# A change to a kernel

A Trainium2 kernel in Tile. Each change is traced through the code before it is run; then its result is given, and at the end why.

## The inputs

From the reference program:

~~~python
D_MODEL = 2048
BATCH = 1
SEQ = 256
DEPTH = 2
HEAD_DIM = 128
ROPE_THETA = 10000.0
NORM_EPS = 1e-6
NEG_INF = -1e30
BIG = 1e9
Q_BLOCK = 128
NSA_HEADS = 4
MLA_HEADS = 6
DIL_HEADS = 6
MIX_WIDTH = (NSA_HEADS + MLA_HEADS + DIL_HEADS) * HEAD_DIM
CMP_LEN = 32
CMP_STRIDE = 16
CMP_HIDDEN = 128
SLC_BLOCK = 64
SLC_TOPK = 16
NSA_WINDOW = 512
Q_LORA = 512
KV_LORA = 512
QK_NOPE = 128
QK_ROPE = 64
V_HEAD = 128
DIL_PATTERNS = ((128, 1), (512, 4), (2048, 16))
MEM_LEN = 256
XATTN_HEADS = 4
XATTN_DIM = XATTN_HEADS * HEAD_DIM
D_FF = 4 * D_MODEL
NSA_Q_W = NSA_HEADS * HEAD_DIM
NSA_KV_W = 6 * HEAD_DIM
NSA_GATE_W = 3 * NSA_HEADS
DIL_W = 3 * DIL_HEADS * HEAD_DIM
IN_SPLITS = (NSA_Q_W, NSA_KV_W, NSA_GATE_W, Q_LORA, KV_LORA, QK_ROPE, DIL_W)
D_IN = NSA_Q_W + NSA_KV_W + NSA_GATE_W + Q_LORA + KV_LORA + QK_ROPE + DIL_W
kernel_name = 'hybrid_nsa_mla_dilated_trunk'
_drawn_inputs = setup_inputs
def setup_inputs(seed: int = 0) -> dict:
    key = jax.random.key(seed)
    keys = list(jax.random.split(key, 32))
    it = iter(keys)
    def w(shape, fan_in):
        return jax.random.normal(next(it), shape, jnp.float32) * fan_in ** -0.5
    def gain(n):
        return 1.0 + 0.05 * jax.random.normal(next(it), (DEPTH, n), jnp.float32)
    x = jax.random.normal(next(it), (BATCH, SEQ, D_MODEL), jnp.float32)
    mem = jax.random.normal(next(it), (BATCH, MEM_LEN, D_MODEL), jnp.float32)
    offset = jax.random.randint(next(it), (BATCH, 1), 0, 4096, dtype=jnp.int32)
    positions = offset + jnp.arange(SEQ, dtype=jnp.int32)[None, :]
    return {
        'x': x,
        'mem': mem,
        'positions': positions,
        'g_mix_pre': gain(D_MODEL),
        'w_in': w((DEPTH, D_MODEL, D_IN), D_MODEL),
        'cmp_pos_emb': w((DEPTH, CMP_LEN, HEAD_DIM), 4),
        'w_cmp_k1': w((DEPTH, CMP_LEN * HEAD_DIM, CMP_HIDDEN), CMP_LEN * HEAD_DIM),
        'w_cmp_k2': w((DEPTH, CMP_HIDDEN, HEAD_DIM), CMP_HIDDEN),
        'w_cmp_v1': w((DEPTH, CMP_LEN * HEAD_DIM, CMP_HIDDEN), CMP_LEN * HEAD_DIM),
        'w_cmp_v2': w((DEPTH, CMP_HIDDEN, HEAD_DIM), CMP_HIDDEN),
        'g_q_lora': gain(Q_LORA),
        'g_kv_lora': gain(KV_LORA),
        'w_uq': w((DEPTH, Q_LORA, MLA_HEADS * (QK_NOPE + QK_ROPE)), Q_LORA),
        'w_ukv': w((DEPTH, KV_LORA, MLA_HEADS * (QK_NOPE + V_HEAD)), KV_LORA),
        'w_out': w((DEPTH, MIX_WIDTH, D_MODEL), MIX_WIDTH),
        'g_mix_post': gain(D_MODEL),
        'g_mem_pre': gain(D_MODEL),
        'g_mem_kv': gain(D_MODEL),
        'w_xq': w((DEPTH, D_MODEL, XATTN_DIM), D_MODEL),
        'w_xkv': w((DEPTH, D_MODEL, 2 * XATTN_DIM), D_MODEL),
        'w_xo': w((DEPTH, XATTN_DIM, D_MODEL), XATTN_DIM),
        'g_mem_post': gain(D_MODEL),
        'g_mlp_pre': gain(D_MODEL),
        'w_up': w((DEPTH, D_MODEL, D_FF), D_MODEL),
        'w_down': w((DEPTH, D_FF, D_MODEL), D_FF),
        'g_mlp_post': gain(D_MODEL),
    }
def setup_inputs(seed=0):
    import zlib
    import numpy as np
    out = dict(_drawn_inputs(seed))
    spreads = {}
    factors = {'g_q_lora': 3.583}
    for name, (base, spread) in spreads.items():
        noise = np.random.default_rng([zlib.crc32(name.encode()), seed]).standard_normal(out[name].shape)
        drawn = base * np.exp(spread * noise) if base else spread * noise
        out[name] = __import__('jax').numpy.asarray(drawn.astype(out[name].dtype))
    for name, factor in factors.items():
        out[name] = (out[name] * factor).astype(out[name].dtype)
    return out
~~~

## The kernel

This version passes the check below. Parts that the changes do not touch are left out, as marked.

~~~python
import heapq
import math
from contextlib import ExitStack
import numpy as np
import concourse.bass as bass
import concourse.tile as tile
from concourse import mybir
from concourse._compat import with_exitstack
from concourse.masks import make_identity
F32 = mybir.dt.float32
F32R = mybir.dt.float32r
I32 = mybir.dt.int32
AF = mybir.ActivationFunctionType
OP = mybir.AluOpType
AX = mybir.AxisListType
D = 2048
S = 256
DEPTH = 2
DFF = 8192
EPS = 1e-6
NEG = -1e30
SC = 128 ** -0.5
SC_MLA = 192 ** -0.5
NCMP = 15
C_Q, C_KV, C_CQ, C_CKV, C_KR, C_DQ, C_DK, C_DV = 0, 512, 1292, 1804, 2316, 2380, 3148, 3916
# ... lines 26 to 33 left out
    def dil(q0, k0):
        d = (q0 + p[:, None]) - (k0 + p[None, :])
        n = (d <= 128).astype(int) + (d % 4 == 0) + (d % 16 == 0)
        ok = (d >= 0) & (n > 0)
        return np.where(ok, np.log(np.maximum(n, 1)) / SC, NEG)
# ... lines 39 to 41 left out
    for tb in range(2):
# ... lines 43 to 48 left out
    def __init__(self, dmas, nk, n, gains, passes):
        self.dmas, self.nk, self.n, self.gains, self.left = dmas, nk, n, gains, passes
        self.h = self.l = self.raw = None
        self.pool = False
        self.done_at = None
class Panel:
    def __init__(self, units, n, kts):
        self.units, self.n, self.kts = units, n, kts
class Part:
    def __init__(self, gen, eng, part):
        self.gen, self.eng, self.part = gen, eng, part
    def __getattr__(self, name):
        f = getattr(self.eng, name)
        def call(*a, **k):
            r = f(*a, **k)
            self.gen.track(self.part, name, a, k)
            return r
        return call
class Core:
    def __init__(self, gen, nc):
        self.tensor = Part(gen, nc.tensor, "pe")
        self.scalar = Part(gen, nc.scalar, "act")
        self.vector = Part(gen, nc.vector, "dve")
        self.gpsimd = Part(gen, nc.gpsimd, "pool")
        self.sync = Part(gen, nc.sync, "dma")
AP = bass.AP
def blocks(ap):
    name = ap.tensor.name
    dims = list(ap.ap)
    o = ap.offset % dims[0][0] if dims[0][0] else ap.offset
    offs = [o]
    for step, num in dims[1:-1]:
        if step >= 64 and num > 1:
            offs = [x + step * i for x in offs for i in range(num)]
        else:
            dims[-1] = (dims[-1][0], dims[-1][1] + step * num // max(dims[-1][0], 1))
    last = (dims[-1][1] - 1) * dims[-1][0] if len(dims) > 1 else 0
    return {(name, b) for x in offs for b in range(x // 128, (x + last) // 128 + 1)}
class Gen:
    WBUF = 8
    RAW = 5
    AHEAD = 7
    LAG = 1.2
    TB = 45
    MARGIN = 0.3
    WARM = 7
    T_MORE = 30.0
    T_TAB = 30.0
    def __init__(self, ctx, tc, io):
        self.tc, self.nc, self.io = tc, Core(self, tc.nc), io
        self.clk = dict(pe=0.0, act=0.0, dve=0.0, pool=0.0, dma=0.0)
        self.rd, self.bank = {}, {}
# ... lines 101 to 103 left out
        self.ready = set()
        self.units = []
        self.nconv = self.ndma = self.ncur = 0
        self.const = ctx.enter_context(tc.tile_pool(name="const", bufs=1))
        self.rawp = ctx.enter_context(tc.tile_pool(name="raw", bufs=self.RAW))
        self.wp = ctx.enter_context(tc.tile_pool(name="w", bufs=self.WBUF))
        self.xp = ctx.enter_context(tc.tile_pool(name="xt", bufs=4))
        self.tp = ctx.enter_context(tc.tile_pool(name="t", bufs=self.TB))
        self.sp = ctx.enter_context(tc.tile_pool(name="s", bufs=40))
        self.pp = ctx.enter_context(tc.tile_pool(name="ps", bufs=8, space=bass.MemoryType.PSUM))
        ctx.enter_context(tc.manual_schedule())
    def tt(self, shape=(512,), dt=F32):
        self.seq += 1
        return self.tp.tile([128] + list(shape), dt, tag="t", name=f"t{self.seq}")
    def st(self, n=16):
        self.seq += 1
        return self.sp.tile([128, 16], F32, tag="s", name=f"s{self.seq}")
    def ps(self):
        self.seq += 1
        return self.pp.tile([128, 512], F32, tag="ps", name=f"p{self.seq}")
    @property
    def t(self):
        return self.clk["pe"]
    @t.setter
    def t(self, v):
        self.clk["pe"] = v
    def ready_at(self, *aps):
        return max((self.rd.get(b, 0.0) for ap in aps for b in blocks(ap)), default=0.0)
    def track(self, part, name, a, k):
# ... lines 133 to 173 left out
        for x in outs:
            for b in blocks(x):
                self.rd[b] = end + lat
    def spawn(self, gen, delay=0.0):
        self.seq += 1
        heapq.heappush(self.heap, (self.t + delay, self.seq, gen))
    def when(self, *aps):
        return max(0.0, self.ready_at(*aps) + self.MARGIN - self.t)
    def run_side(self):
        again = []
        while self.heap and self.heap[0][0] <= self.t:
            _, _, g = heapq.heappop(self.heap)
            try:
                d = next(g)
            except StopIteration:
                continue
            self.seq += 1
            again.append((self.t + d, self.seq, g))
        for a in again:
            heapq.heappush(self.heap, a)
    def tick(self):
        self.pump()
        self.run_side()
    def require(self, flag):
        n = 0
        while flag not in self.ready:
            self.t = max(self.t + 0.02, self.heap[0][0] if self.heap else 0.0)
            self.pump()
            self.run_side()
            n += 1
            assert n < 2000, flag
    def wait(self, *flags):
        while not all(f in self.ready for f in flags):
            yield 0.3
# ... lines 208 to 226 left out
    def load(self, u):
        self.seq += 1
        u.raw = self.rawp.tile([128, 2, 512], F32, tag="raw", name=f"r{self.seq}")
        if self.ndma >= self.RAW:
            self.dep = self.units[self.ndma - self.RAW].conv_at
        for sel, ap in u.dmas:
            self.nc.sync.dma_start(sel(u.raw), ap)
        self.dep = 0.0
    def convert(self, u):
        nc = self.nc
        self.seq += 1
        u.h = self.wp.tile([128, 2, 512], F32R, tag="wh", name=f"h{self.seq}")
        u.l = self.wp.tile([128, 2, 512], F32R, tag="wl", name=f"l{self.seq}")
# ... lines 240 to 259 left out
    def gain_col(self, i):
        return self.gT[:, i:i + 1]
# ... lines 262 to 274 left out
    def feed(self):
        while self.ndma < len(self.units) and self.ndma < self.nconv + self.RAW:
            self.load(self.units[self.ndma])
            self.ndma += 1
    def use(self, u):
        i = self.units.index(u, max(0, self.ncur - 16))
        self.ncur = max(self.ncur, i)
        while u.h is None:
            self.convert(self.units[self.nconv])
            self.nconv += 1
            self.feed()
        return u.h, u.l
    def drop(self, u):
        u.left -= 1
        if u.left == 0:
            u.done_at = self.t
            u.h = u.l = None
    def mm3(self, o, ah, al, bh, bl, first, last):
        mm = self.nc.tensor.matmul
        mm(o, ah, bh, start=first, stop=False, skip_group_check=True)
        mm(o, ah, bl, start=False, stop=False, skip_group_check=True)
        mm(o, al, bh, start=False, stop=last, skip_group_check=True)
    def gemm_a(self, panel, lhs, tbs=(0, 1), banks=None):
        n = panel.n
        if banks is None:
            banks = {tb: self.ps() for tb in tbs}
        total = sum(u.nk for u in panel.units)
        i = 0
        for u in panel.units:
            for tb in tbs:
                lhs(u.kt, tb)
            h, l = self.use(u)
            for k in range(u.nk):
                for tb in tbs:
                    xh, xl = lhs(u.kt + k, tb)
                    self.mm3(banks[tb][:, :n], xh, xl, h[:, k, :n], l[:, k, :n], i == 0, i == total - 1)
                i += 1
                if k == u.nk - 1:
                    self.drop(u)
                self.tick()
        return banks
# ... lines 316 to 336 left out
    def gemm_w(self, panel, nblk, mov, both):
# ... lines 338 to 355 left out
        return banks
    def part_mean(self, ssq, scale):
        nc = self.nc
        nc.vector.tensor_reduce(ssq[:, 4:5], ssq[:, 0:3], axis=AX.X, op=OP.add)
        nc.vector.tensor_scalar(ssq[:, 4:5], ssq[:, 4:5], scale, EPS, op0=OP.mult, op1=OP.add)
# ... lines 361 to 368 left out
        def vyy():
            if eng is None and n == 1:
                e.scalar_tensor_tensor(t, y, v, y, op0=OP.mult, op1=OP.mult)
            else:
                e.tensor_mul(t, y, y)
                e.tensor_mul(t, t, v)
# ... lines 375 to 387 left out
    def mean_eps(self, out, ssq, n):
        nc = self.nc
        if ssq.shape[-1] > 1:
            nc.vector.tensor_reduce(out, ssq, axis=AX.X, op=OP.add)
            nc.vector.tensor_scalar(out, out, 1.0 / n, EPS, op0=OP.mult, op1=OP.add)
        else:
            nc.vector.tensor_scalar(out, ssq, 1.0 / n, EPS, op0=OP.mult, op1=OP.add)
    def square_sum(self, src, out):
        self.nc.scalar.activation(self.junk[:, :src.shape[-1]], src, AF.Square, accum_out=out)
    def setup(self):
        nc, io = self.nc, self.io
        c = self.const
        self.cst = c.tile([128, K_END], F32, name="cst")
        graw, graw3 = self.tt()[:, :128], self.tt()[:, :128]
        graw2 = self.tt()[:, :128]
        self.gT = c.tile([128, 208], F32, name="gT")
        self.junk = c.tile([128, 512], F32, name="junk")
# ... lines 405 to 426 left out
        posi = c.tile([128, 4], I32, name="posi")
# ... lines 428 to 434 left out
        for tb in range(2):
            self.spawn(self.first_x(tb))
        def more():
            yield self.T_MORE
            yield self.when(graw2, graw3)
            b = self.ps()
            nc.tensor.transpose(b[:, 128:224], graw3[0:96, :], self.ident[0:96, 0:96])
            nc.scalar.activation(self.gT[:, 32:128], b[:, 128:224], AF.Copy)
            nc.tensor.transpose(b[:, :80], graw2[0:80, :], self.ident[0:80, 0:80])
            nc.scalar.activation(self.gT[:, 128:208], b[:, :80], AF.Copy)
            yield self.T_TAB
            self.tables()
        self.spawn(more())
    def g_index(self, which, l):
        return {"mix": 0, "mem": 32, "kv": 64, "mlp": 96}[which] + 16 * l
    def g_lora(self, which, l):
        return 128 + 64 + {"q": 0, "kv": 8}[which] + 4 * l
    def pos_emb(self, l):
        return self.gT[:, 128 + 32 * l:128 + 32 * l + 32]
    def tables(self):
        nc, c = self.nc, self.const
        posf = c.tile([128, 4], F32, name="posf")
# ... lines 457 to 460 left out
        W = 192
# ... lines 462 to 489 left out
        self.cos = c.tile([128, 3, 128], F32, name="cosd")
        self.sin = c.tile([128, 3, 128], F32, name="sind")
        self.cos_r = c.tile([128, 2, 64], F32, name="cosr")
        self.sin_r = c.tile([128, 2, 64], F32, name="sinr")
# ... lines 494 to 506 left out
    def new_xt(self):
        self.seq += 1
        self.XT = [self.xp.tile([128, 4, 2, 256], F32R, tag="xt", name=f"xt{self.seq}_{c}") for c in range(4)]
        self.rs = self.st()
        self.ep = self.seq
        return self.XT
    def xlhs(self, ep):
        XT = self.XT
        def f(kt, tb):
            self.require(("x", ep, kt // 4, tb))
            a = slice(tb * 128, tb * 128 + 128)
            return XT[kt // 4][:, kt % 4, 0, a], XT[kt // 4][:, kt % 4, 1, a]
        return f
    def xmov(self):
        XT = self.XT
        return lambda kt: (XT[kt // 4][:, kt % 4, 0, :], XT[kt // 4][:, kt % 4, 1, :])
    def xboth(self):
        XT = self.XT
        return lambda kt: XT[kt // 4][:, kt % 4, :, :]
    def x_transpose(self, XT, tb, c):
        b = self.ps()
        for j in range(4):
            self.nc.tensor.transpose(b[:, j * 128:j * 128 + 128], self.H[tb][c][:, j * 128:j * 128 + 128], self.ident)
        v = b.rearrange("p (k t) -> p k t", k=4)
        a = slice(tb * 128, tb * 128 + 128)
        self.nc.scalar.activation(XT[c][:, :, 0, a], v, AF.Copy)
        def low():
            self.nc.vector.tensor_sub(XT[c][:, :, 1, a], v, XT[c][:, :, 0, a].bitcast(F32))
        return low
    def h_rstd(self, tb, rs, ep):
        q = self.st()
        for c in range(4):
            self.square_sum(self.H[tb][c], q[:, c:c + 1])
        v = self.st()
        self.mean_eps(v[:, 0:1], q[:, 0:4], D)
        self.rsqrt(rs[:, tb:tb + 1], v[:, 0:1], self.nc.gpsimd)
        self.ready.add(("rs", ep, tb))
    def first_x(self, tb):
        XT, rs, ep = self.XT0
        for c in range(4):
            yield self.when(self.H[tb][c])
            low = self.x_transpose(XT, tb, c)
            low()
            self.ready.add(("x", ep, c, tb))
        self.h_rstd(tb, rs, ep)
    def chain(self, tb, yg, ssq, XT, rs, ep, r2=None, late=0.0):
        nc = self.nc
        v, s = self.st(), self.st()
        scale = 1.0 / D if r2 is None else r2[:, 2 + tb:3 + tb]
        nc.vector.scalar_tensor_tensor(v[:, 0:1], ssq[:, 3:4], scale, ssq[:, 4:5], op0=OP.mult, op1=OP.add)
        self.rsqrt(s[:, 0:1], v[:, 0:1], times=None if r2 is None else r2[:, tb:tb + 1])
        def upd(c):
            if c in self.UPD_POOL:
                nc.gpsimd.tensor_scalar(yg[c], yg[c], s[:, 0:1], None, op0=OP.mult)
                nc.gpsimd.tensor_add(self.H[tb][c], self.H[tb][c], yg[c])
                return
            nc.vector.scalar_tensor_tensor(self.H[tb][c], yg[c], s[:, 0:1], self.H[tb][c], op0=OP.mult, op1=OP.add)
# ... lines 564 to 584 left out
    def load_post(self, g, l):
        ts = []
        for c in range(4):
            t = self.tt()
            src = self.io[g][l:l + 1, c * 512:c * 512 + 512]
            self.nc.sync.dma_start(t, bass.AP(tensor=src.tensor, offset=src.offset, ap=[[0, 128], [1, 512]]))
            ts.append(t)
        return ts
    def y_evac(self, bank, g, ssq):
        y = self.tt()
        self.square_sum(bank, ssq)
        self.nc.vector.tensor_mul(y, bank, g)
        return y
    def rope(self, src, cos, sin, n, d, pr=slice(0, 128)):
        nc = self.nc
        hf = d // 2
        a, b = self.tt(), self.tt()
        av = a[:, :n * d].rearrange("p (h d) -> p h d", d=d)[pr]
        bv = b[:, :n * d].rearrange("p (h d) -> p h d", d=d)[pr]
        m = cos.shape[0]
        nc.vector.tensor_mul(av, src, cos[:, None, :].to_broadcast([m, n, d]))
        nc.vector.tensor_mul(bv[:, :, 0:hf], src[:, :, hf:d], sin[:, None, 0:hf].to_broadcast([m, n, hf]))
        nc.vector.tensor_mul(bv[:, :, hf:d], src[:, :, 0:hf], sin[:, None, hf:d].to_broadcast([m, n, hf]))
        nc.vector.tensor_add(av, av, bv)
        return a, av
    def transpose_group(self, srcs, parts=128):
        nc = self.nc
        b = self.ps()
        for j, s in enumerate(srcs):
            nc.tensor.transpose(b[:parts, j * 128:j * 128 + 128], s, self.ident)
        t = self.tt((4, 128))
        n = len(srcs) * 128
        nc.scalar.activation(t.rearrange("p a b -> p (a b)")[:parts, :n], b[:parts, :n], AF.Copy)
        return t
    def scores(self, terms, mask, scale, gate=None):
        nc = self.nc
        b = self.ps()
        for i, (qb, kb) in enumerate(((0, 0), (1, 0), (1, 1))):
            for j, (q, k) in enumerate(terms):
                nc.tensor.matmul(b[:, i * 128:i * 128 + 128], q(qb), k(kb), start=(j == 0), stop=(j == len(terms) - 1))
        e = self.tt()
        m = self.st()
        for qb, (a, z) in enumerate(((0, 128), (128, 384))):
            nc.vector.tensor_tensor_reduce(e[:, a:z], b[:, a:z], mask[:, a:z], op0=OP.add, op1=OP.max, scale=1.0,
                                           scalar=-3e38, accum_out=m[:, qb:qb + 1])
        nc.vector.tensor_scalar(m[:, 2:4], m[:, 0:2], -scale, None, op0=OP.mult)
        for qb, (a, z) in enumerate(((0, 128), (128, 384))):
            nc.scalar.activation(e[:, a:z], e[:, a:z], AF.Exp, scale=scale, bias=m[:, 2 + qb:3 + qb],
                                 accum_out=m[:, 4 + qb:5 + qb])
        nc.vector.reciprocal(m[:, 6:8], m[:, 4:6])
        if gate is not None:
            nc.vector.tensor_mul(m[:, 6:8], m[:, 6:8], gate)
        for qb, (a, z) in enumerate(((0, 128), (128, 384))):
            nc.vector.tensor_scalar(e[:, a:z], e[:, a:z], m[:, 6 + qb:7 + qb], None, op0=OP.mult)
        return e
    def probs_t(self, e):
        nc = self.nc
        b = self.ps()
        for i in range(3):
            nc.tensor.transpose(b[:, i * 128:i * 128 + 128], e[:, i * 128:i * 128 + 128], self.ident)
        p = self.tt()
        nc.scalar.activation(p[:, :384], b[:, :384], AF.Copy)
        return p
    def split_out(self, o, key):
        t = self.tt((2, 256), F32R)
        self.nc.scalar.activation(t[:, 0, :], o, AF.Copy)
        self.nc.vector.tensor_sub(t[:, 1, :], o, t[:, 0, :].bitcast(F32))
        self.OT[key] = t
        self.ready.add(("o", self.layer, key))
    def pv(self, o, p, v, first, last):
        mm = self.nc.tensor.matmul
        mm(o, v(0), p[:, 0:256], start=first, stop=False)
        mm(o[:, 128:256], v(1), p[:, 256:384], start=False, stop=last)
    def head(self, key, terms, v, mask, scale, lane):
        e = self.scores(terms, mask, scale)
        yield self.when(e)
        p = self.probs_t(e)
        yield self.when(p)
        o = self.ps()[:, :256]
        self.pv(o, p, v, True, True)
        self.split_out(o, key)
        yield 0.3
    def lane(self, gens):
        for g in gens:
            yield from g
    def plan_layer(self, l):
        io, P = self.io, {}
        w = io["w_in"][l]
        gm = self.g_index("mix", l)
        pl = lambda c0, n, passes=1: self.plan(w, 0, 16, c0, n, gain=gm, passes=passes)
        P["cq"] = pl(C_CQ, 512, 2 if l else 1)
        P["ckv"] = pl(C_CKV, 512)
        P["krq"] = pl(C_KR, 448)
        if l == 0:
            for m in range(DEPTH):
# ... lines 680 to 683 left out
        def strided(off, width, cnt, step):
            def f(v):
                out = []
                for k in range(2):
                    src = v[:, k, off - off % step:off - off % step + cnt * step] \
                        .rearrange("p (h d) -> p h d", d=step)[:, :, off % step:off % step + width]
                    sel = lambda t, k=k: t[:, k, :cnt * width].rearrange("p (h d) -> p h d", d=width)
                    out.append((sel, src))
                return out
            return f
# ... lines 694 to 697 left out
        for i in range(3):
            P["ukv", i] = self.plan(io["w_ukv"][l], 0, 4, 512 * i, 512, gain=gk)
        P["kc"] = pl(C_KV, 384)
        P["vs"] = pl(C_KV + 384, 396)
        us = []
        for r in range(0, 32, 4):
            d = []
            for j, nm in enumerate(("w_cmp_k1", "w_cmp_v1")):
                src = io[nm][l][r * 128:(r + 4) * 128, :].rearrange("(r p) n -> p r n", p=128)
                d.append((lambda t, j=j: t.rearrange("p a b -> p (a b)").rearrange("p (r j n) -> p r j n", j=2, n=128)[:, :, j, :], src))
            u = Unit(d, 2, 512, None, 1)
            u.kt = r
# ... lines 710 to 736 left out
    UPD_POOL = (3,)
    ON_POOL = (5,)
    XO_POOL = (1, 3, 5)
    def proj_evac(self, bank, n, tb, rs, ep):
        self.require(("rs", ep, tb))
        t = self.tt()
        self.nc.scalar.activation(t[:, :n], bank[:, :n], AF.Copy, scale=rs[:, tb:tb + 1])
        return t
# ... lines 745 to 764 left out
    def split_tiles(self):
        return [[self.tt((2, 256), F32R) for _ in range(2)] for _ in range(2)]
# ... lines 767 to 770 left out
        for tb in range(2):
# ... lines 772 to 774 left out
        for tb in range(2):
# ... lines 776 to 781 left out
        for tb in range(2):
# ... lines 783 to 800 left out
    def cross_kv(self, P):
        nc = self.nc
        self.KV = []
        def mov(kt):
            self.require(("mem", kt // 2))
            h, lo = self.MT[kt // 2]
            return h[:, kt % 2, :], lo[:, kt % 2, :]
        def lhs(kt, tb):
            h, lo = self.MT[kt // 2]
            a = slice(tb * 128, tb * 128 + 128)
            return h[:, kt % 2, a], lo[:, kt % 2, a]
        for m in range(DEPTH):
            banks = self.gemm_b(P["xk", m], 4, mov)
            K = []
# ... lines 815 to 819 left out
            V = []
# ... lines 821 to 826 left out
    def mixer(self, l, P):
        nc = self.nc
        self.layer = l
        ep, rs = self.ep, self.rs
        lhs = self.xlhs(ep)
        self.OT = {}
        caus = self.cst[:, K_CAUS:K_CAUS + 384]
        dilm = self.cst[:, K_DIL:K_DIL + 384]
        L = {}
        cqT = self.split_tiles()
        b = {} if l else self.gemm_a(P["cq"], lhs)
        for tb in range(2):
            if l:
                b = self.gemm_a(P["cq"], lhs, (tb,))
            def cq_task(b=b, tb=tb):
                yield from self.wait(("rs", ep, tb))
                t = self.proj_evac(b[tb], 512, tb, rs, ep)
                yield from self.lora_norm(t, tb, "cq", cqT)
# ... lines 845 to 849 left out
        for tb in range(2):
# ... lines 851 to 853 left out
        krq = [self.proj_evac(b[tb], 448, tb, rs, ep) for tb in range(2)]
        qd0 = {}
        kpe = self.tt((2, 128))
        def krq_task():
            yield from self.wait("tables")
            for tb in range(2):
                a, av = self.rope(krq[tb][:, 64:448].rearrange("p (h d) -> p h d", d=128), self.cos[:, tb, :],
# ... lines 861 to 874 left out
        def low_lhs(T, name):
            def f(kt, tb):
                self.require((name, l, tb))
                a = slice(tb * 128, tb * 128 + 128)
                return T[0][kt // 2][:, kt % 2, a], T[1][kt // 2][:, kt % 2, a]
            return f
        def low_mov(T, name):
            def f(kt):
                self.require((name, l, 0))
                self.require((name, l, 1))
                return T[0][kt // 2][:, kt % 2, :], T[1][kt // 2][:, kt % 2, :]
            return f
        b = self.gemm_a(P["uqp"], low_lhs(cqT, "cq"))
        qpe = {}
        qp_raw = []
        for tb in range(2):
# ... lines 891 to 893 left out
        def qpe_task():
            yield from self.wait("tables")
            for tb in range(2):
                a, av = self.rope(qp_raw[tb][:, :384].rearrange("p (h d) -> p h d", d=64), self.cos_r[:, tb, :],
                                  self.sin_r[:, tb, :], 6, 64)
                yield self.when(a)
                qpe[tb] = self.transpose_group([a[:, j * 128:j * 128 + 128] for j in range(3)])
                yield 0.3
            self.ready.add(("qpe", l))
        self.spawn(qpe_task())
        qn, kn, vm = [], [], []
        def pair_evac(b, n):
            t = self.tt((2, 256))
            nc.scalar.activation(t.rearrange("p a b -> p (a b)")[:, :n], b[:, :n], AF.Copy)
            return t
        for i in range(2):
            b = self.gemm_b(P["uqn%d" % i], 3, low_mov(cqT, "cq"))
            qn.append(pair_evac(b[0], 512))
            qn.append(pair_evac(b[1], 256))
        qn_of = {0: (0, 0), 1: (0, 1), 2: (1, 0), 3: (2, 0), 4: (2, 1), 5: (3, 0)}
        cqT = None
        mv, lh = low_mov(ckT, "ckv"), low_lhs(ckT, "ckv")
        for i in range(3):
            pn = P["ukv", i]
            bk, bv = self.ps(), self.ps()
            for u in pn.units:
                h, lo = self.use(u)
                for k in range(2):
# ... lines 922 to 924 left out
                    for j in range(2):
                        o = bk[:, j * 256:j * 256 + 256]
                        c = slice(j * 256, j * 256 + 128)
                        nc.tensor.matmul(o, h[:, k, c], xh, start=f and j == 0, stop=False, skip_group_check=True)
                        nc.tensor.matmul(o, h[:, k, c], xl, start=False, stop=False, skip_group_check=True)
                        nc.tensor.matmul(o, lo[:, k, c], xh, start=False, stop=z and j == 1, skip_group_check=True)
                    for tb in range(2):
                        sh, sl = lh(kt, tb)
                        hv = h[:, k, :].rearrange("p (j e d) -> p j e d", j=2, e=2)[:, :, 1, :]
                        lv = lo[:, k, :].rearrange("p (j e d) -> p j e d", j=2, e=2)[:, :, 1, :]
                        o = bv[:, tb * 256:tb * 256 + 256].rearrange("p (j d) -> p j d", j=2)
                        self.mm3(o, sh, sl, hv, lv, f and tb == 0, z and tb == 1)
                    if k == 1:
                        self.drop(u)
                    self.tick()
            kn.append(pair_evac(bk, 512))
            vm.append(pair_evac(bv, 512))
            self.ready.add(("ukv", l, i))
        ckT = None
        def mla_head(hd):
            yield from self.wait(("ukv", l, hd // 2), ("qpe", l), ("krq", l))
            qt, qi = qn_of[hd]
            yield self.when(qn[qt], kn[hd // 2], qpe[0], qpe[1], kpe)
            hf = 64 * (hd % 2)
            tn = (lambda tb: qn[qt][:, qi, tb * 128:tb * 128 + 128],
                  lambda kb: kn[hd // 2][:, hd % 2, kb * 128:kb * 128 + 128])
            tp = (lambda tb: qpe[tb][hf:hf + 64, hd // 2, :], lambda kb: kpe[hf:hf + 64, kb, :])
            v = lambda kb: vm[hd // 2][:, kb, (hd % 2) * 128:(hd % 2) * 128 + 128]
            yield from self.head(4 + hd, [tn, tp], v, caus, SC_MLA, 0)
        self.spawn(self.lane([mla_head(h) for h in (0, 2, 4)]))
        self.spawn(self.lane([mla_head(h) for h in (1, 3, 5)]), 2.0)
        b = self.gemm_a(P["kc"], lhs)
        kc = [self.proj_evac(b[tb], 384, tb, rs, ep) for tb in range(2)]
        X = {}
        def cmp_task():
            yield self.when(*kc)
            bt = self.ps()
            for e in range(2):
                for tb in range(2):
                    nc.tensor.transpose(bt[:, e * 256 + tb * 128:e * 256 + tb * 128 + 128],
                                        kc[tb][:, e * 128:e * 128 + 128], self.ident)
            pe = self.pos_emb(l)
            for hf in range(2):
                x = self.tt((16, 32))
                if hf:
                    nc.vector.memset(x.rearrange("p r (e c) -> p r e c", e=2)[:, :, :, 15:16], 0.0)
                n = 15 if hf else 16
                for e in range(2):
                    src = bt[:, e * 256:e * 256 + 256].rearrange("p (c r) -> p r c", r=16)[:, :, hf:hf + n]
                    nc.vector.tensor_add(x[:, :, e * 16:e * 16 + n], src,
                                         pe[:, hf * 16:hf * 16 + 16][:, :, None].to_broadcast([128, 16, n]))
                xh, xl = self.tt((16, 32), F32R), self.tt((16, 32), F32R)
                nc.scalar.activation(xh, x, AF.Copy)
                nc.vector.tensor_sub(xl, x, xh.bitcast(F32))
                X[hf] = (xh, xl)
                yield 1.0
            self.ready.add(("cmpx", l))
        self.spawn(cmp_task())
        kT = {}
        b = self.gemm_a(P["vs"], lhs)
        vs = [self.proj_evac(b[tb], 396, tb, rs, ep) for tb in range(2)]
        gates = self.st()
        gates2 = self.st()
        gt = [gates, gates2]
        v_sw = vs
        def ks_task():
            yield from self.wait("tables")
            for tb in range(2):
                g = gt[tb][:, 0:12]
                nc.scalar.activation(g, vs[tb][:, 384:396], AF.Exp, scale=-1.0)
                nc.vector.tensor_scalar(g, g, 1.0, None, op0=OP.add)
                nc.vector.reciprocal(g, g)
# ... lines 997 to 1017 left out
        X = None
# ... lines 1019 to 1021 left out
        cm = {}
        def cmp2():
# ... lines 1024 to 1047 left out
            nc.scalar.activation(kk[0:15, 0:128], bk[0:15, 0:128], AF.Copy)
            yield from self.wait("tables")
            a, av = self.rope(kk[0:15, 0:128].rearrange("p (h d) -> p h d", d=128), self.cos[0:15, 2, :],
                              self.sin[0:15, 2, :], 1, 128, slice(0, 15))
# ... lines 1052 to 1060 left out
        nqT = {}
        pc = {}
        def nq_task():
            for tb in range(2):
                a, av = self.rope(nq[tb].rearrange("p (h d) -> p h d", d=128), self.cos[:, tb, :],
                                  self.sin[:, tb, :], 4, 128)
                yield self.when(a)
                nqT[tb] = self.transpose_group([a[:, j * 128:j * 128 + 128] for j in range(4)])
                yield 0.3
            self.ready.add(("nqT", l))
            yield from self.wait(("cmp", l))
            yield self.when(nqT[0], nqT[1], cm["k"], cm["v"])
            bs = self.ps()
            for tb in range(2):
                for j in range(4):
                    o = (tb * 4 + j) * 16
                    nc.tensor.matmul(bs[:, o:o + 15], nqT[tb][:, j, :], cm["k"], start=True, stop=True)
            e = self.tt((2, 256))
            ev = e[:, 0, 0:128].rearrange("p (g c) -> p g c", c=16)[:, :, 0:15]
            e4 = e[:, 0, 0:128].rearrange("p (t h c) -> p t h c", t=2, c=16)[:, :, :, 0:15]
            sv = bs[:, 0:128].rearrange("p (t h c) -> p t h c", t=2, c=16)[:, :, :, 0:15]
            pp = self.tt((2, 256))
            nc.vector.memset(pp[:, 0, :], 0.0)
            pv4 = pp[:, 0, :].rearrange("p (t h c) -> p t h c", t=2, c=32)[:, :, :, 0:15]
            pv3 = pp[:, 0, :].rearrange("p (g c) -> p g c", c=32)[:, :, 0:15]
            madd = self.cst[:, K_CADD:K_CADD + 32].rearrange("p (t c) -> p t c", t=2)[:, :, 0:15]
            m01 = self.cst[:, K_C01:K_C01 + 32].rearrange("p (t c) -> p t c", t=2)[:, :, 0:15]
            m = self.st()
            m2 = self.st()
            for tb in range(2):
                nc.vector.tensor_add(e4[:, tb], sv[:, tb], madd[:, tb, None, :].to_broadcast([128, 4, 15]))
            nc.vector.tensor_reduce(m[:, 0:8], ev, axis=AX.X, op=OP.max)
            nc.vector.tensor_sub(ev, ev, m[:, 0:8][:, :, None].to_broadcast([128, 8, 15]))
            nc.scalar.activation(ev, ev, AF.Exp, scale=SC)
            nc.vector.tensor_reduce(m[:, 8:16], ev, axis=AX.X, op=OP.add)
            nc.vector.reciprocal(m2[:, 0:8], m[:, 8:16])
            for tb in range(2):
                nc.vector.tensor_mul(m2[:, 4 * tb:4 * tb + 4], m2[:, 4 * tb:4 * tb + 4],
                                     gt[tb][:, 0:12].rearrange("p (h g) -> p h g", g=3)[:, :, 0])
                nc.vector.tensor_mul(e4[:, tb], e4[:, tb], m01[:, tb, None, :].to_broadcast([128, 4, 15]))
            nc.vector.tensor_mul(pv3, ev, m2[:, 0:8][:, :, None].to_broadcast([128, 8, 15]))
            yield self.when(pp)
            bt = self.ps()
            for tb in range(2):
                nc.tensor.transpose(bt[:, tb * 128:tb * 128 + 128], pp[:, 0, tb * 128:tb * 128 + 128], self.ident)
            nc.scalar.activation(pp[:, 1, :], bt[:, 0:256], AF.Copy)
            pc["t"] = pp[:, 1, :]
            self.ready.add(("pc", l))
        self.spawn(nq_task())
        def nsa_head(hd):
            yield from self.wait(("nqT", l), ("kT", l))
            gb = self.st()
            yield self.when(*[t[b] for t in (nqT, kT) for b in range(2)])
            for br in range(2):
                for tb in range(2):
                    nc.vector.tensor_copy(gb[:, 2 * br + tb:2 * br + tb + 1], gt[tb][:, 3 * hd + 1 + br:3 * hd + 2 + br])
            q = lambda tb: nqT[tb][:, hd, :]
            es = []
            for br in range(2):
                es.append(self.scores([(q, lambda kb, br=br: kT[kb][:, br, :])], caus, SC, gate=gb[:, 2 * br:2 * br + 2]))
                yield 1.0
            ps_ = []
            for br in range(2):
                yield self.when(es[br])
                ps_.append(self.probs_t(es[br]))
            yield from self.wait(("pc", l))
            yield self.when(ps_[0], ps_[1], pc["t"])
            o = self.ps()[:, :256]
            self.pv(o, ps_[0], lambda kb: vs[kb][:, 0:128], True, False)
            self.pv(o, ps_[1], lambda kb: vs[kb][:, 256:384], False, False)
            nc.tensor.matmul(o, cm["v"][32 * hd:32 * hd + 15, :], pc["t"][32 * hd:32 * hd + 15, :], start=False, stop=True)
            self.split_out(o, hd)
            yield 0.3
        self.spawn(self.lane([nsa_head(h) for h in (0, 2)]))
        self.spawn(self.lane([nsa_head(h) for h in (1, 3)]), 2.5)
        def rot_task(raw, out, flag):
            for tb in range(2):
                a, av = self.rope(raw[tb][:, :384].rearrange("p (h d) -> p h d", d=128), self.cos[:, tb, :],
                                  self.sin[:, tb, :], 3, 128)
                yield self.when(a)
                out[tb] = self.transpose_group([a[:, j * 128:j * 128 + 128] for j in range(3)])
                yield 0.3
            self.ready.add(flag)
        def dil_head(g, j, qT, kTd, v):
            yield from self.wait(("dq", l, g), ("dk", l, g), ("dv", l, g))
            yield self.when(*[t[b] for t in (qT, kTd, v) for b in range(2)])
            yield from self.head(10 + 3 * g + j, [(lambda tb: qT[tb][:, j, :], lambda kb: kTd[kb][:, j, :])],
                                 lambda kb: v[kb][:, j * 128:j * 128 + 128], dilm, SC, 0)
        qT = qd0
        self.ready.add(("dq", l, 0))
        for g in range(2):
            kTd, v = {}, {}
            if g:
                qT = {}
                b = self.gemm_a(P["dq1"], lhs)
                raw = [self.proj_evac(b[tb], 384, tb, rs, ep) for tb in range(2)]
                self.spawn(rot_task(raw, qT, ("dq", l, 1)))
            b = self.gemm_a(P["dk%d" % g], lhs)
            raw = [self.proj_evac(b[tb], 384, tb, rs, ep) for tb in range(2)]
            self.spawn(rot_task(raw, kTd, ("dk", l, g)))
            b = self.gemm_a(P["dv%d" % g], lhs)
            for tb in range(2):
                v[tb] = self.proj_evac(b[tb], 384, tb, rs, ep)
            self.ready.add(("dv", l, g))
            self.spawn(self.lane([dil_head(g, j, qT, kTd, v) for j in (0, 2)]))
            self.spawn(self.lane([dil_head(g, 1, qT, kTd, v)]), 2.0)
        raw = kTd = v = qT = None
        post = self.load_post("g_mix_post", l)
        def olhs(kt, tb):
            self.require(("o", l, kt))
            t = self.OT[kt]
            a = slice(tb * 128, tb * 128 + 128)
            return t[:, 0, a], t[:, 1, a]
        self.out_proj([P["wo", p] for p in range(4)], olhs, post)
        self.OT = None
    def out_proj(self, panels, lhs, post):
        ssq = [self.st(), self.st()]
        yg = [[None] * 4, [None] * 4]
        for p in range(3):
            b = self.gemm_a(panels[p], lhs)
            for tb in range(2):
                yg[tb][p] = self.y_evac(b[tb], post[p], ssq[tb][:, p:p + 1])
        XT = self.new_xt()
        for tb in range(2):
            self.part_mean(ssq[tb], 1.0 / D)
        for tb in range(2):
            b = self.gemm_a(panels[3], lhs, (tb,))
            yg[tb][3] = self.y_evac(b[tb], post[3], ssq[tb][:, 3:4])
            self.spawn(self.chain(tb, yg[tb], ssq[tb], XT, self.rs, self.ep))
            self.run_side()
    def xattn(self, l, P):
        nc = self.nc
        self.layer = l
        ep, rs = self.ep, self.rs
        lhs = self.xlhs(ep)
        K, V = self.KV[l]
        OH = [[self.tt((4, 128), F32R) for _ in range(2)] for _ in range(2)]
        def att(tb, bank):
            q = self.tt()
            nc.scalar.activation(q, bank, AF.Copy)
            yield self.when(q)
            qT = self.transpose_group([q[:, j * 128:j * 128 + 128] for j in range(4)])
            yield from self.wait(("rs", ep, tb))
            yield self.when(qT)
            sr = self.st()
            nc.vector.tensor_scalar(sr[:, 0:1], rs[:, tb:tb + 1], SC, None, op0=OP.mult)
            E, B = [], []
            m = self.st()
            for pr in range(2):
                b = self.ps()
                for j in range(2):
                    nc.tensor.matmul(b[:, j * 256:j * 256 + 256], qT[:, 2 * pr + j, :],
                                     K[pr][:, j, :], start=True, stop=True)
                B.append(b)
            for pr in range(2):
                a = slice(2 * pr, 2 * pr + 2)
# ... lines 1217 to 1231 left out
            PT = []
# ... lines 1233 to 1252 left out
        for tb in range(2):
# ... lines 1254 to 1257 left out
        XT = self.new_xt()
        for tb in range(2):
# ... lines 1260 to 1270 left out
    def mlp(self, l, P, last):
        nc = self.nc
        ep, rs = self.ep, self.rs
        lhs, mov, both = self.xlhs(ep), self.xmov(), self.xboth()
        y = [[None] * 4, [None] * 4]
        ssq = [self.st(), self.st()]
        def relu2(banks, pair):
            r = self.tt((2, 256))
            for j in range(2):
                nc.scalar.activation(r[:, j, :], banks[j][:, 256:512], AF.Copy)
            for j in range(2):
                nc.vector.tensor_add(r[:, j, :], banks[j][:, 0:256], r[:, j, :])
            nc.vector.scalar_tensor_tensor(r, r, 0.0, r, op0=OP.max, op1=OP.mult)
            h, lo = pair
            nc.scalar.activation(h, r, AF.Copy)
            nc.vector.tensor_sub(lo, r, h.bitcast(F32))
# ... lines 1287 to 1302 left out
        for q in range(4):
# ... lines 1304 to 1316 left out
            if q == 3:
                post = self.load_post("g_mlp_post", l)
                XT = None if last else self.new_xt()
# ... lines 1320 to 1323 left out
            def hlhs(kt, tb):
                if q == 0:
                    self.require(("up0", l, tb))
                h, lo = hid[kt // 2]
                a = slice(tb * 128, tb * 128 + 128)
                return h[:, kt % 2, a], lo[:, kt % 2, a]
            def evac(tb, p, bank):
                if q == 0:
                    y[tb][p] = self.tt()
                    nc.scalar.activation(y[tb][p], bank, AF.Copy)
                else:
                    nc.vector.tensor_add(y[tb][p], y[tb][p], bank)
                if q == 3:
                    self.square_sum(y[tb][p], ssq[tb][:, p:p + 1])
                    yg = self.tt()
                    nc.vector.tensor_mul(yg, y[tb][p], post[p])
                    y[tb][p] = yg
# ... lines 1341 to 1353 left out
    def run(self):
# ... lines 1355 to 1357 left out
        XT = self.new_xt()
# ... lines 1359 to 1370 left out
def trunk_kernel(ctx: ExitStack, tc: tile.TileContext, io):
    Gen(ctx, tc, io).run()
_INS = ["x", "mem", "positions", "g_mix_pre", "w_in", "cmp_pos_emb", "w_cmp_k1", "w_cmp_k2", "w_cmp_v1", "w_cmp_v2",
        "g_q_lora", "g_kv_lora", "w_uq", "w_ukv", "w_out", "g_mix_post", "g_mem_pre", "g_mem_kv", "w_xq", "w_xkv",
        "w_xo", "g_mem_post", "g_mlp_pre", "w_up", "w_down", "g_mlp_post"]
_OUTS = [((1, S, D), "float32")]
def kernel(**inputs):
# ... lines 1378 to 1383 left out
    for name, a in data.items():
        arrays[f"in_{name}_dram"] = a
        io[name] = nc.dram_tensor(f"in_{name}_dram", a.shape, mybir.dt.from_np(a.dtype), kind="ExternalInput").ap()
    for i, (shape, dtype) in enumerate(_OUTS):
        io["out"] = nc.dram_tensor(f"out_{i}_dram", shape, mybir.dt.from_np(np.dtype(dtype)), kind="ExternalOutput").ap()
# ... lines 1389 to 1393 left out
~~~

## The check

Each version is built for the chip and then run in the instruction-level simulator with its race detector on. The run must end, and the outputs must be finite and agree with the reference within bounds. A version can fail by a data race, a semaphore race, a deadlock, NaN or inf, wrong values, a read of memory that it has not written, or a refusal by the build. The simulator fills memory that was never written with NaN and refuses most reads of bytes that still belong to an earlier tile. Tile gives a tile its slot at its first write; tiles of one tag take their slots in the order in which the code first writes them, while other ready work may be reordered; a deadlock over slots is found when the kernel is built.

## Change 1, to the kernel above

~~~diff
--- before.py
+++ after.py
@@ -645,24 +645,34 @@
         p = self.tt()
         nc.scalar.activation(p[:, :384], b[:, :384], AF.Copy)
         return p
-    def split_out(self, o, key):
-        t = self.tt((2, 256), F32R)
-        self.nc.scalar.activation(t[:, 0, :], o, AF.Copy)
-        self.nc.vector.tensor_sub(t[:, 1, :], o, t[:, 0, :].bitcast(F32))
-        self.OT[key] = t
-        self.ready.add(("o", self.layer, key))
+    def split_out(self, o, keys):
+        n = len(keys)
+        if n == 1:
+            t = self.tt((2, 256), F32R)
+            th, tl = t[:, 0:1, :], t[:, 1:2, :]
+        else:
+            th, tl = self.tt((2, 256), F32R), self.tt((2, 256), F32R)
+        v = o[:, 0:256 * n].rearrange("p (a b) -> p a b", b=256)
+        self.nc.scalar.activation(th, v, AF.Copy)
+        self.nc.vector.tensor_sub(tl, v, th.bitcast(F32))
+        for j, key in enumerate(keys):
+            self.OT[key] = (th[:, j, :], tl[:, j, :])
+            self.ready.add(("o", self.layer, key))
     def pv(self, o, p, v, first, last):
         mm = self.nc.tensor.matmul
         mm(o, v(0), p[:, 0:256], start=first, stop=False)
         mm(o[:, 128:256], v(1), p[:, 256:384], start=False, stop=last)
-    def head(self, key, terms, v, mask, scale, lane):
-        e = self.scores(terms, mask, scale)
-        yield self.when(e)
-        p = self.probs_t(e)
-        yield self.when(p)
-        o = self.ps()[:, :256]
-        self.pv(o, p, v, True, True)
-        self.split_out(o, key)
+    def heads(self, hs, mask, scale):
+        es = [self.scores(terms, mask, scale) for _, terms, _ in hs]
+        yield self.when(*es)
+        ps = [self.probs_t(e) for e in es]
+        yield self.when(*ps)
+        for i in range(0, len(hs), 2):
+            o = self.ps()
+            two = hs[i:i + 2]
+            for j, (_, _, v) in enumerate(two):
+                self.pv(o[:, 256 * j:256 * j + 256], ps[i + j], v, True, True)
+            self.split_out(o, [key for key, _, _ in two])
         yield 0.3
     def lane(self, gens):
         for g in gens:
@@ -941,18 +951,18 @@
             vm.append(pair_evac(bv, 512))
             self.ready.add(("ukv", l, i))
         ckT = None
-        def mla_head(hd):
-            yield from self.wait(("ukv", l, hd // 2), ("qpe", l), ("krq", l))
-            qt, qi = qn_of[hd]
-            yield self.when(qn[qt], kn[hd // 2], qpe[0], qpe[1], kpe)
-            hf = 64 * (hd % 2)
-            tn = (lambda tb: qn[qt][:, qi, tb * 128:tb * 128 + 128],
-                  lambda kb: kn[hd // 2][:, hd % 2, kb * 128:kb * 128 + 128])
-            tp = (lambda tb: qpe[tb][hf:hf + 64, hd // 2, :], lambda kb: kpe[hf:hf + 64, kb, :])
-            v = lambda kb: vm[hd // 2][:, kb, (hd % 2) * 128:(hd % 2) * 128 + 128]
-            yield from self.head(4 + hd, [tn, tp], v, caus, SC_MLA, 0)
-        self.spawn(self.lane([mla_head(h) for h in (0, 2, 4)]))
-        self.spawn(self.lane([mla_head(h) for h in (1, 3, 5)]), 2.0)
+        def mla_heads(i):
+            yield from self.wait(("ukv", l, i), ("qpe", l), ("krq", l))
+            yield self.when(*[qn[qn_of[2 * i + e][0]] for e in range(2)], kn[i], qpe[0], qpe[1], kpe)
+            def one(e):
+                hd = 2 * i + e
+                qt, qi = qn_of[hd]
+                hf = 64 * e
+                tn = (lambda tb: qn[qt][:, qi, tb * 128:tb * 128 + 128], lambda kb: kn[i][:, e, kb * 128:kb * 128 + 128])
+                tp = (lambda tb: qpe[tb][hf:hf + 64, i, :], lambda kb: kpe[hf:hf + 64, kb, :])
+                return 4 + hd, [tn, tp], lambda kb: vm[i][:, kb, e * 128:e * 128 + 128]
+            yield from self.heads([one(0), one(1)], caus, SC_MLA)
+        self.spawn(self.lane([mla_heads(i) for i in range(3)]))
         b = self.gemm_a(P["kc"], lhs)
         kc = [self.proj_evac(b[tb], 384, tb, rs, ep) for tb in range(2)]
         X = {}
@@ -1107,32 +1117,35 @@
             pc["t"] = pp[:, 1, :]
             self.ready.add(("pc", l))
         self.spawn(nq_task())
-        def nsa_head(hd):
+        def nsa_heads(hds):
             yield from self.wait(("nqT", l), ("kT", l))
-            gb = self.st()
+            gb = {hd: self.st() for hd in hds}
             yield self.when(*[t[b] for t in (nqT, kT) for b in range(2)])
-            for br in range(2):
-                for tb in range(2):
-                    nc.vector.tensor_copy(gb[:, 2 * br + tb:2 * br + tb + 1], gt[tb][:, 3 * hd + 1 + br:3 * hd + 2 + br])
-            q = lambda tb: nqT[tb][:, hd, :]
-            es = []
-            for br in range(2):
-                es.append(self.scores([(q, lambda kb, br=br: kT[kb][:, br, :])], caus, SC, gate=gb[:, 2 * br:2 * br + 2]))
-                yield 1.0
-            ps_ = []
-            for br in range(2):
-                yield self.when(es[br])
-                ps_.append(self.probs_t(es[br]))
+            for hd in hds:
+                for br in range(2):
+                    for tb in range(2):
+                        nc.vector.tensor_copy(gb[hd][:, 2 * br + tb:2 * br + tb + 1],
+                                              gt[tb][:, 3 * hd + 1 + br:3 * hd + 2 + br])
+            def score(br):
+                return [self.scores([(lambda tb, hd=hd: nqT[tb][:, hd, :], lambda kb: kT[kb][:, br, :])], caus, SC,
+                                    gate=gb[hd][:, 2 * br:2 * br + 2]) for hd in hds]
+            e0 = score(0)
+            yield self.when(*e0)
+            p0 = [self.probs_t(e) for e in e0]
+            e1 = score(1)
+            yield self.when(*e1)
+            p1 = [self.probs_t(e) for e in e1]
             yield from self.wait(("pc", l))
-            yield self.when(ps_[0], ps_[1], pc["t"])
-            o = self.ps()[:, :256]
-            self.pv(o, ps_[0], lambda kb: vs[kb][:, 0:128], True, False)
-            self.pv(o, ps_[1], lambda kb: vs[kb][:, 256:384], False, False)
-            nc.tensor.matmul(o, cm["v"][32 * hd:32 * hd + 15, :], pc["t"][32 * hd:32 * hd + 15, :], start=False, stop=True)
-            self.split_out(o, hd)
+            yield self.when(*p0, *p1, pc["t"])
+            o = self.ps()
+            for j, hd in enumerate(hds):
+                oj = o[:, 256 * j:256 * j + 256]
+                self.pv(oj, p0[j], lambda kb: vs[kb][:, 0:128], True, False)
+                self.pv(oj, p1[j], lambda kb: vs[kb][:, 256:384], False, False)
+                nc.tensor.matmul(oj, cm["v"][32 * hd:32 * hd + 15, :], pc["t"][32 * hd:32 * hd + 15, :], start=False, stop=True)
+            self.split_out(o, hds)
             yield 0.3
-        self.spawn(self.lane([nsa_head(h) for h in (0, 2)]))
-        self.spawn(self.lane([nsa_head(h) for h in (1, 3)]), 2.5)
+        self.spawn(self.lane([nsa_heads((0, 1)), nsa_heads((2, 3))]))
         def rot_task(raw, out, flag):
             for tb in range(2):
                 a, av = self.rope(raw[tb][:, :384].rearrange("p (h d) -> p h d", d=128), self.cos[:, tb, :],
@@ -1141,11 +1154,13 @@
                 out[tb] = self.transpose_group([a[:, j * 128:j * 128 + 128] for j in range(3)])
                 yield 0.3
             self.ready.add(flag)
-        def dil_head(g, j, qT, kTd, v):
+        def dil_heads(g, qT, kTd, v):
             yield from self.wait(("dq", l, g), ("dk", l, g), ("dv", l, g))
             yield self.when(*[t[b] for t in (qT, kTd, v) for b in range(2)])
-            yield from self.head(10 + 3 * g + j, [(lambda tb: qT[tb][:, j, :], lambda kb: kTd[kb][:, j, :])],
-                                 lambda kb: v[kb][:, j * 128:j * 128 + 128], dilm, SC, 0)
+            def one(j):
+                return (10 + 3 * g + j, [(lambda tb: qT[tb][:, j, :], lambda kb: kTd[kb][:, j, :])],
+                        lambda kb: v[kb][:, j * 128:j * 128 + 128])
+            yield from self.heads([one(j) for j in range(3)], dilm, SC)
         qT = qd0
         self.ready.add(("dq", l, 0))
         for g in range(2):
@@ -1162,15 +1177,14 @@
             for tb in range(2):
                 v[tb] = self.proj_evac(b[tb], 384, tb, rs, ep)
             self.ready.add(("dv", l, g))
-            self.spawn(self.lane([dil_head(g, j, qT, kTd, v) for j in (0, 2)]))
-            self.spawn(self.lane([dil_head(g, 1, qT, kTd, v)]), 2.0)
+            self.spawn(dil_heads(g, qT, kTd, v))
         raw = kTd = v = qT = None
         post = self.load_post("g_mix_post", l)
         def olhs(kt, tb):
             self.require(("o", l, kt))
-            t = self.OT[kt]
+            th, tl = self.OT[kt]
             a = slice(tb * 128, tb * 128 + 128)
-            return t[:, 0, a], t[:, 1, a]
+            return th[:, a], tl[:, a]
         self.out_proj([P["wo", p] for p in range(4)], olhs, post)
         self.OT = None
     def out_proj(self, panels, lhs, post):
~~~

### Trace

1. The hunks in order.
 - `split_out(o, keys)`: one key uses one "t" tile as high and low halves; two keys use two F32R "t" tiles, high for both heads and low for both. `OT[key]` becomes a pair of slices.
 - `head` becomes `heads`: scores for all entries, then transposes, then one "ps" bank per two heads, at columns 0:256 and 256:512.
 - MLA: six generators on two lanes become three pair generators on one lane.
 - NSA: four heads on two lanes become two pairs on one lane; two `gb` tiles of tag "s" per pair.
 - Dilated: three heads per `g` in one generator; the bank holds heads 0 and 1, and head 2 gets its own.
 - `olhs` unpacks the pair.
 No explicit semaphore changes.

2. Does the second head's `start=True` damage the first head's result in the shared bank? For j=0 `pv` issues `mm(o, v(0), p[:, 0:256], start=True, stop=False)` on columns 0:256, then `mm(o[:, 128:256], v(1), ..., start=False, stop=True)` on 128:256. For j=1 the first matmul writes 256:512 with start and the next writes 384:512 without it. The Trainium skill's PSUM page says that `first_mm` clears the written-bits of the whole 2 KiB bank on the quadrants written, not the data. At that moment head 0 has no matmul left to add, so cleared bits over 0:256 cost nothing. Bits on 256:512 are set again by the start matmul, so 384:512 accumulates. Matmuls complete in program order per the skill's TensorE page. The loop runs `pv` for j=0 fully before j=1, which closes this.

3. The same question for NSA, with three contributors per head. For j=0: `pv(oj, p0[0], ..., True, False)`, `pv(oj, p1[0], ..., False, False)`, then the `cm["v"]` matmul with `stop=True`, five matmuls into 0:256. Only then does j=1 start at 256:512. If j=1's start came between them, the partial sum would be overwritten; the loop nest `for j, hd in enumerate(hds)` keeps all five together.

4. Does a group check object, since `pv` opens on 256 columns and gives stop on only the last 128? In `heads` the second head opens another group in that bank. The printed passing `scores` opens and closes three groups in one bank, so several closed groups per bank are accepted there, but each of its stops covers its own full range. How the group check treats a stop on a sub-range followed by a start elsewhere in the bank is not printed. The old code already let ScalarE and VectorE read columns 0:128 after such a stop. This remains a small uncertainty with no shown failure.

5. Row tiles: the `cm["v"][32 * hd:32 * hd + 15, :]` matmul uses a row strip at 0, 32, 64 or 96, and now the next head's 128-row matmul into the same bank follows it. The PSUM page warns of different row tiles writing one bank at once. The two short-row matmuls of a pair never follow each other: four full-row matmuls stand between. A full-row matmul includes the short one's row group, so the two are not disjoint row tiles that could run side by side. No two disjoint strips write this bank consecutively.

6. PSUM readers: `split_out` reads `v`, columns 0:512 as `[128, 2, 256]`, after both heads' matmuls are issued; ScalarE writes `th`, VectorE reads `v` and `th`. Could the two readers collide in one bank? Tile serializes same-bank pairs of different engines within a tensor, and the low subtraction also depends on `th`. Ordered. 512 FP32 columns are exactly 2048 bytes, one bank.

7. Shapes in `split_out`. n=2: `th` is `[128,2,256]`, `v` matches, and `th[:, j, :]` is `[128,256]`. n=1: `t[:, 0:1, :]` is `[128,1,256]`, `v` has a=1, and `th[:, 0, :]` is `[128,256]`. `olhs` slices `th[:, a]` with 128 columns, giving a `[128,128]` stationary operand. F32R is written by ScalarE and VectorE into SBUF as before. The high part is what `tl` subtracts, via `th.bitcast(F32)`. All legal.

8. Do keys and closures hit the right data? MLA pair i gives hd=2i, 2i+1: keys 4+hd cover 4..9; `hf = 64 * e` equals the old `64 * (hd % 2)`; `qn_of` picks tiles (0,0),(0,1), then (1,0),(2,0), then (2,1),(3,0). The ukv flag i replaces hd//2. In `one(e)` the values are call locals, so the late-run value lambda sees its own e. Dilated `one(j)` covers 10..12 for g=0 and 13..15 for g=1; `qT`, `kTd` and `v` are parameters, so the later `raw = kTd = v = qT = None` does not reach them. NSA `score` binds `hd=hd` and uses `br` immediately. All 16 OT keys are published.

9. Waits removed with the lanes: `("ukv", l, i)`, `("qpe", l)`, `("krq", l)`, `("nqT", l)`, `("kT", l)`, `("pc", l)` and the three dilated flags are all still waited on, before the first use of `qpe`, `kpe`, `cm` and `pc["t"]`. `gt` is written in `ks_task`, partly left out; its use in `nsa_heads` still follows the `kT` wait. No read moves before its flag.

10. Slots of "ps": do three back-to-back `scores` exhaust eight banks? Each call finishes all readers of its bank (`tensor_tensor_reduce` into `e`) before the next `self.ps()`. The output bank is allocated and evacuated with no yield between. In code order at most one such bank is open per burst. No growth of held banks.

11. Slots of "t" (45): OT takes 6 for MLA, 4 for NSA, 2+1 twice for dilated: 16, the same as one per head. Transients: MLA es 2 + ps 2, against two lanes of e and p; NSA e0, p0, e1, p1 for two heads, against two lanes of two each; dilated three e plus three p per g, against two lanes with one pair each. So growth is about two to three tiles per dilated group, while a paired output also holds its tiles until the projection, as before. A total cannot be formed: cross-attention tiles, `cmp2` and `ks_task` are partly left out. A slot deadlock is possible, not shown.

12. Slots of "s" (40): `gb` is two per pair on one lane, against one on each of two lanes. Score statistics live only within `scores`. No growth.

13. Can a side task starve `require`, which asserts below 2000 rounds? Each round jumps at least to the heap's next time, and no flag waits on a later panel: `olhs` needs only spawned generators, all spawned before `out_proj`. NSA key 0 needs `pc`, which `nq_task` provides. The chain ends.

14. Weighing: no certain fault was met. The riskiest new access is the second head's start in the bank that holds the first head's finished sum; it is closed by the per-head order of `pv` and by the clear touching bits, not data. What remains is "t" slot pressure from the three-head dilated bursts and the group check of step 4. The forecast is a pass.

Verdict before the run: it passes the check (chance of passing: 74 in 100).

### Result

The version failed with a data race.

~~~text
PsumBankConflict: PSUM bank conflict (core 0): PE WRITE(p664_3789) and the earlier PE WRITE(p664_3789) both use PSUM bank 2, partitions 0-31, and nothing orders them: the earlier instruction is PE instruction #1904 and engine PE is only synchronized with PE instructions through #1872. PSUM collision: two Tensor Engine matmuls from different row tiles (stationary operands at SBUF partitions 0 and 32, tiling mode 32x128) write the same PSUM bank quadrant (partitions 0-127 and 0-127) without ordering. The PE array runs different row tiles of one tiling mode concurrently; on trn2 this is NRT error 1004 (PSUM_COLLISION) at 4 or more fp32 columns per matmul and silently wrong sums at 1-2 columns.
Prior Instruction I-3794 :  PE Matmult out=[dt.float32@p664_3789_set:[[512, 128], [1, 256]]] in=[dt.float32@t596_3445_set+256:[[512, 15], [1, 256]], dt.float32@t544_3224_set:[[512, 15], [1, 128]]] start_tensor_calc=False stop_tensor_calc=True tile_size=(32, 128) tile_position=(0, 0) 
Current Instruction I-3799 :  PE Matmult out=[dt.float32@p664_3789_set+256:[[512, 128], [1, 256]]] in=[dt.float32@t596_3445_set+16640:[[512, 15], [1, 256]], dt.float32@t544_3224_set+16384:[[512, 15], [1, 128]]] start_tensor_calc=False stop_tensor_calc=True tile_size=(32, 128) tile_position=(32, 0)  update:S[PE_49]+=10
~~~

## Trying a fix

The message names two PE writes to bank 2 in tile p664, I-3794 at columns 0:256 and I-3799 at 256:512. Each reads 15 rows in mode 32x128, from tile positions (0, 0) and (32, 0). They are the `cm["v"]` matmuls of heads 0 and 1: five issues apart, with four `pv` matmuls between them, which supply no wait. PE is synchronized with itself only through #1872, while the earlier write is #1904. Issue order does not order different row tiles of one tiling mode, and disjoint columns do not help in one bank quadrant. The change set this off with one `o = self.ps()` for both `hds`. A repair needs a bank per row tile; padding to full rows would rest on the left-out fill of `cm["v"]`. The pairs in `heads` use full-row `pv` matmuls and can keep sharing.

~~~diff
--- before.py
+++ after.py
@@ -1138,11 +1138,10 @@
             yield from self.wait(("pc", l))
             yield self.when(*p0, *p1, pc["t"])
-            o = self.ps()
             for j, hd in enumerate(hds):
-                oj = o[:, 256 * j:256 * j + 256]
+                oj = self.ps()[:, :256]
                 self.pv(oj, p0[j], lambda kb: vs[kb][:, 0:128], True, False)
                 self.pv(oj, p1[j], lambda kb: vs[kb][:, 256:384], False, False)
                 nc.tensor.matmul(oj, cm["v"][32 * hd:32 * hd + 15, :], pc["t"][32 * hd:32 * hd + 15, :], start=False, stop=True)
-            self.split_out(o, hds)
+                self.split_out(oj, [hd])
             yield 0.3
         self.spawn(self.lane([nsa_heads((0, 1)), nsa_heads((2, 3))]))
~~~

Each NSA head now accumulates in its own bank, so no bank receives short matmuls from two row tiles before its readers release it. `split_out` with one key takes one "t" tile, still two per pair, and in the code each "ps" tile is evacuated before the next is written. MLA keeps one row strip per score bank. The remaining risk is a later fault hidden by this one, such as in the dilated heads; a pass is likely. Chance of passing: 89 in 100.

The patched version passed the check.

The run confirms the separate banks; the patched version was not run on a chip. The patch cures the fault, since the two heads' matmuls no longer share a bank. It gives up the shared bank and the joint evacuation for NSA pairs, and keeps the pairing. "A repair needs a bank per row tile" is too strict: a semaphore wait between the two short-row writes would also order them. The printed code shows no other place to mend.

## Why change 1 failed

The Trainium skill's PSUM page decides the case: different row tiles may not access one PSUM bank at the same time, and software must synchronize them. Before the change each `nsa_head` took its own bank, and so made only one short-row write to it.

For a chip it is unclear: whether four intervening full-row matmuls keep these two writes apart was not run.

The trace in hindsight. Step 5 went wrong. It quoted the right line, `cm["v"][32 * hd:32 * hd + 15, :]`, and named the right warning, then closed it because "four full-row matmuls stand between". That counted intervening queue traffic as synchronization. Tile leaves two TensorE writes to one bank with queue order only, which is not enough across row tiles of one tiling mode. The `o = self.ps()` above the loop, with `32 * hd` differing inside it, showed the breach.

Step 2 holds: the `pv` matmuls it orders are all full-row. Step 14 named the shared bank as riskiest, but for the wrong access, the second head's start. Step 11's "t" pressure and step 4's group check did not stop the patched version, which keeps the three-head bursts and the shared banks of `heads`.

To carry over. When a change packs several heads into one PSUM bank, list the starting partitions of every matmul's stationary operand that writes it. If two short-row matmuls of one tiling mode start in different 32-row strips and write the same 32-partition quadrant of the bank, do not count queue order or matmuls between them as synchronization.
